# A change to a kernel

A Trainium2 kernel in raw Bass. Each change is traced through the code before it is run; then its result is given, and at the end why.

## The inputs

From the reference program:

~~~python
D_MODEL = 1024
BATCH = 1
SEQ = 256
DEPTH = 2
N_MIXERS = 2
D_FF = 2816
NORM_EPS = 1e-6
N_NORMS = 6
MACARON_WEIGHT = 0.5
GLA_HEADS = 4
GLA_DK = D_MODEL // 2
GLA_DV = D_MODEL
GLA_HK = GLA_DK // GLA_HEADS
GLA_HV = GLA_DV // GLA_HEADS
GLA_RANK = 16
GLA_GATE_NORMALIZER = 16.0
GLA_CHUNK = 64
GLA_IN = 2 * GLA_DK + 2 * GLA_DV + GLA_RANK
SSD_EXPAND = 2
SSD_DI = SSD_EXPAND * D_MODEL
SSD_HEADDIM = 64
SSD_HEADS = SSD_DI // SSD_HEADDIM
SSD_STATE = 128
SSD_GROUPS = 8
SSD_HPG = SSD_HEADS // SSD_GROUPS
SSD_CONV = 4
SSD_CHUNK = 64
SSD_CONV_DIM = SSD_DI + 2 * SSD_GROUPS * SSD_STATE
SSD_IN = SSD_DI + SSD_CONV_DIM + SSD_HEADS
kernel_name = 'hybrid_gla_ssd_macaron_sandwich'
_drawn_inputs = setup_inputs
def setup_inputs(seed: int = 0) -> dict:
    key = jax.random.key(seed)
    ks = jax.random.split(key, 20)
    f32 = jnp.float32
    n_gla = (DEPTH + 1) // 2
    n_ssd = DEPTH // 2
    def nrm(k, shape, scale):
        return jax.random.normal(k, shape, f32) * scale
    x = nrm(ks[0], (BATCH, SEQ, D_MODEL), 1.0)
    ffn_w_gate = nrm(ks[1], (DEPTH, 2, D_MODEL, D_FF), D_MODEL ** -0.5)
    ffn_w_up = nrm(ks[2], (DEPTH, 2, D_MODEL, D_FF), D_MODEL ** -0.5)
    ffn_w_down = nrm(ks[3], (DEPTH, 2, D_FF, D_MODEL), D_FF ** -0.5)
    norm_gain = 1.0 + nrm(ks[4], (DEPTH, N_NORMS, D_MODEL), 0.05)
    gla_w_in = nrm(ks[5], (n_gla, D_MODEL, GLA_IN), D_MODEL ** -0.5)
    gla_w_gk2 = nrm(ks[6], (n_gla, GLA_RANK, GLA_DK), GLA_RANK ** -0.5)
    gla_b_gk = nrm(ks[7], (n_gla, GLA_DK), 0.1)
    gla_norm = 1.0 + nrm(ks[8], (n_gla, GLA_DV), 0.05)
    gla_w_out = nrm(ks[9], (n_gla, GLA_DV, D_MODEL), GLA_DV ** -0.5)
    ssd_w_in = nrm(ks[10], (n_ssd, D_MODEL, SSD_IN), D_MODEL ** -0.5)
    ssd_conv_w = nrm(ks[11], (n_ssd, SSD_CONV, SSD_CONV_DIM), SSD_CONV ** -0.5)
    ssd_conv_b = nrm(ks[12], (n_ssd, SSD_CONV_DIM), 0.05)
    dt0 = jnp.exp(jax.random.uniform(ks[13], (n_ssd, SSD_HEADS), f32, math.log(1e-3), math.log(0.1)))
    ssd_dt_bias = dt0 + jnp.log(-jnp.expm1(-dt0))
    ssd_A_log = jnp.log(jax.random.uniform(ks[14], (n_ssd, SSD_HEADS), f32, 1.0, 16.0))
    ssd_D = 1.0 + nrm(ks[15], (n_ssd, SSD_HEADS), 0.1)
    ssd_norm = 1.0 + nrm(ks[16], (n_ssd, SSD_DI), 0.05)
    ssd_w_out = nrm(ks[17], (n_ssd, SSD_DI, D_MODEL), SSD_DI ** -0.5)
    return {'x': x, 'ffn_w_gate': ffn_w_gate, 'ffn_w_up': ffn_w_up, 'ffn_w_down': ffn_w_down,
            'norm_gain': norm_gain, 'gla_w_in': gla_w_in, 'gla_w_gk2': gla_w_gk2, 'gla_b_gk': gla_b_gk,
            'gla_norm': gla_norm, 'gla_w_out': gla_w_out, 'ssd_w_in': ssd_w_in, 'ssd_conv_w': ssd_conv_w,
            'ssd_conv_b': ssd_conv_b, 'ssd_dt_bias': ssd_dt_bias, 'ssd_A_log': ssd_A_log, 'ssd_D': ssd_D,
            'ssd_norm': ssd_norm, 'ssd_w_out': ssd_w_out}
def setup_inputs(seed=0):
    import zlib
    import numpy as np
    out = dict(_drawn_inputs(seed))
    spreads = {}
    factors = {}
    for name, (base, spread) in spreads.items():
        noise = np.random.default_rng([zlib.crc32(name.encode()), seed]).standard_normal(out[name].shape)
        drawn = base * np.exp(spread * noise) if base else spread * noise
        out[name] = __import__('jax').numpy.asarray(drawn.astype(out[name].dtype))
    for name, factor in factors.items():
        out[name] = (out[name] * factor).astype(out[name].dtype)
    return out
~~~

## The kernel

This version passes the check below. Parts that the changes do not touch are left out, as marked.

~~~python
from contextlib import ExitStack
import concourse.bass as bass
from concourse import mybir
ALU = mybir.AluOpType
ACT = mybir.ActivationFunctionType
F32 = mybir.dt.float32
F32R = mybir.dt.float32r
I32 = mybir.dt.int32
P = 128
T = 256
NT = T // P
D = 1024
# ... lines 13 to 16 left out
NF = D_FF // UW
# ... lines 18 to 40 left out
PAIRED = ("gla",)
def uses_in(kind, slot):
    if kind == "ffn":
        return (0, 0, NF - NF // 2, NF // 2)[slot]
    first = (-1, -1, 0, 0)[slot] if kind in PAIRED else 0
    return (GLA_H if kind == "gla" else SSD_G) + (0, 0, 1, -1)[slot] + first
# ... lines 47 to 90 left out
        self.before = self.base + self.k
# ... lines 92 to 95 left out
def trunk(nc, x, ffn_w_gate, ffn_w_up, ffn_w_down, norm_gain, gla_w_in, gla_w_gk2, gla_b_gk,
          gla_norm, gla_w_out, ssd_w_in, ssd_conv_w, ssd_conv_b, ssd_dt_bias, ssd_A_log, ssd_D,
          ssd_norm, ssd_w_out, out):
    with ExitStack() as ctx:
# ... lines 100 to 129 left out
        zr = sb("zr", [P, P], F32R)
# ... lines 131 to 145 left out
        ps = ctx.enter_context(nc.psum_tensor("ps", [P, 8, 512], F32))
# ... lines 147 to 158 left out
        A, B, C, E = 4, 5, 6, 7
# ... lines 160 to 190 left out
        p1_out, p2_out, p3_out = sem("p1_out"), sem("p2_out"), sem("p3_out")
# ... lines 192 to 199 left out
        def gain_row(j):
            return norm_gain.rearrange("l n d -> (l n) d")[j:j + 1, :].broadcast_to([P, D])
        block = ctx.enter_context(nc.Block())
        @block.sync
        def _(sp):
# ... lines 205 to 208 left out
            def load_cols(slot, w, col, count):
                dst = raw[:, slot, :].rearrange("p (k n) -> p k n", k=KD)
                src = cols(w, at(col))
                if count is not None:
                    sp.wait_ge(lo_done[slot], count)
# ... lines 214 to 216 left out
            def load_two(slot, w, col0, col1, count):
                dst = raw[:, slot, :].rearrange("p (k c n) -> p k c n", k=KD, c=2)
                starts = at(col0), at(col1)
                if count is not None:
                    sp.wait_ge(lo_done[slot], count)
                for c, col in enumerate(starts):
                    sp.dma_start(dst[:, :, c, :], cols(w, col, P)).then_inc(loaded[slot], 16)
            def load_rows(slot, w, row, count):
                dst = raw[:, slot, :].rearrange("p (j n) -> p j n", j=2)
                starts = at(row), at(row + P)
                if count is not None:
                    sp.wait_ge(lo_done[slot], count)
# ... lines 229 to 240 left out
            def load_first(ph, slot):
# ... lines 242 to 244 left out
                count = used_before(ph, slot)
# ... lines 246 to 256 left out
                count = count if count else None
                if slot == SLOT_P1:
                    load_cols(slot, ssd_w_in[0], DI, count)
                else:
                    load_two(slot, ssd_w_in[0], 2 * DI, 2 * DI + 1024, count)
# ... lines 262 to 265 left out
            for ph, (kind, layer, which) in enumerate(PHASES):
                n0 = first_use(ph)
                if kind == "ffn":
                    wg, wu, wd = (w[layer, which] for w in (ffn_w_gate, ffn_w_up, ffn_w_down))
                    units = gate_units_before(ph)
                    def load_down(u):
                        slot, use = down_use(u)
                        count = use + n0[slot]
                        load_rows(slot, wd, u * UW, count if count else None)
# ... lines 275 to 292 left out
                else:
# ... lines 294 to 305 left out
                    def used(g, slot):
                        count = g + n0[slot]
                        return None if isinstance(count, int) and count == 0 else count
                    def load_out(g):
                        slot, count = out_unit(g, n, n0)
                        fresh = isinstance(count, int) and count == 0
                        load_rows(slot, wo, g * UW, None if fresh else count)
# ... lines 313 to 337 left out
        def _(pool):
# ... lines 339 to 343 left out
            step(pool.memset(zr[:, :].bitcast(F32), 0.0))
# ... lines 345 to 350 left out
            for dst, src in (
# ... lines 352 to 356 left out
                    (hb[:, 0, :], ssd_A_log.broadcast_to([P, SSD_H])),
                    (hb[:, 1, :], ssd_D.broadcast_to([P, SSD_H])),
                    (hb[:, 2, :], ssd_dt_bias.broadcast_to([P, SSD_H])),
# ... lines 360 to 372 left out
            def side_products(g, proj, scan, outp):
# ... lines 374 to 377 left out
                def heads(ap, n):
                    return ap.rearrange("p t (h o) -> p t h o", o=1).broadcast_to([P, n, HPG, HD])
# ... lines 380 to 382 left out
                pool.tensor_tensor(out=by_head(xw)[:, 0], in0=by_head(xtok)[:, 0],
                                   in1=dtv[:, WST, 0, hs].rearrange("p (h o) -> p h o", o=1).broadcast_to([P, HPG, HD]),
# ... lines 385 to 389 left out
                for t in range(NT):
                    pool.tensor_tensor(out=by_head(dx)[:, t], in0=by_head(xtok)[:, t],
                                       in1=hb[:, 1, hs].rearrange("p (h o) -> p h o", o=1).broadcast_to([P, HPG, HD]),
                                       op=ALU.mult).then_inc(tok_mul, 1)
            for b in range(NPH):
# ... lines 395 to 397 left out
                if PHASES[b][0] == "ssd":
                    pool.wait_ge(cs_stored, 16)
                    for g in range(SSD_G):
                        rows = cs_rows[g * HPG:(g + 1) * HPG, :].rearrange("(o h) t -> o h t", o=1).broadcast_to([P, HPG, T])
# ... lines 402 to 411 left out
        def _(act):
            def hi(slot, count):
                act.wait_ge(loaded[slot], (count + 1) * 32)
                if not (isinstance(count, int) and count == 0):
                    act.wait_ge(tile_mm[slot], count * 2)
                act.activation(ws[:, slot, 0, :], raw[:, slot, :], ACT.Copy).then_inc(hi_done[slot], 1)
            def tiles_out(slot, count, banks, outs, done, scales=(1.0, 1.0)):
                for c in range(2):
                    act.wait_ge(tile_mm[slot], count * 2 + c + 1)
# ... lines 421 to 451 left out
            def gate_up_hi(unit, q, first=None):
# ... lines 453 to 460 left out
                if first is not None:
                    for s in range(2):
                        if used_before(first, s):
                            act.wait_ge(tile_mm[s], 2 * used_before(first, s))
# ... lines 465 to 518 left out
            def ffn(ph):
# ... lines 520 to 555 left out
                last = units + NF - 1
                hi(SLOT_DOWN[0], NF // 2 + n0[SLOT_DOWN[0]])
                same = starts_with_pair(ph + 1)
                if same:
                    for q in range(3):
                        gate_up_hi(last + 1, q)
                for t in range(NT):
                    gate(last, t, A)
                hT_high(hiddens + NF - 1, 0, 0)
                if same:
                    gate_up_hi(last + 1, 3)
                elif ph + 1 < NPH:
                    first_hi(ph + 1, SLOT_P1)
            def gla_start(ph, n0):
                unit = gate_units_before(ph)
                def pair_out(t):
# ... lines 572 to 575 left out
                    act.activation(vs[:, t, :], ps[:, t, UW:2 * UW], ACT.Copy, scale=R2[:, t:t + 1]).then_inc(p3_out, 1)
# ... lines 577 to 608 left out
            def ssd_start(n0):
# ... lines 610 to 634 left out
                tiles_out(SLOT_P3, n0[SLOT_P3], C, [zf[:, t, :] for t in range(2)], p3_out)
            def mixer(ph, kind, n):
# ... lines 637 to 640 left out
                def body(g, proj, scan, outp):
                    if not scan and not outp:
                        return
                    first = isinstance(g, int) and g == 1
                    if scan:
                        if not first:
# ... lines 647 to 650 left out
                        act.wait_ge(p3_out if ssd else p2_out, 2 * (g - 1 + G) + 2)
# ... lines 652 to 665 left out
                    if scan:
                        act.wait_ge(tok_T, g - 1 + G + 1)
                        if ssd:
                            if not first:
# ... lines 670 to 691 left out
                    if ssd and first:
# ... lines 693 to 716 left out
                    if proj:
                        tiles_out(SLOT_P3, g + n0[SLOT_P3], C, [(zf if ssd else vs)[:, t, :] for t in range(2)], p3_out,
# ... lines 719 to 735 left out
        def _(dve):
            step = Links(dve, dve_step)
            def lo(slot, count):
                dve.wait_ge(hi_done[slot], count + 1)
# ... lines 740 to 743 left out
            def rsqrt2(ss, width):
# ... lines 745 to 749 left out
                for _ in range(3):
# ... lines 751 to 756 left out
            def newton(y, mh, a, last):
                step(dve.scalar_tensor_tensor(out=a, in0=y, scalar=mh, in1=y, op0=ALU.mult, op1=ALU.mult))
                last(dve.scalar_tensor_tensor(out=y, in0=a, scalar=1.5, in1=y, op0=ALU.add, op1=ALU.mult))
# ... lines 760 to 865 left out
            def ffn(ph):
# ... lines 867 to 901 left out
                last = units + NF - 1
                lo(SLOT_DOWN[0], NF // 2 + n0[SLOT_DOWN[0]])
                same = starts_with_pair(ph + 1)
                if same:
                    for q in range(3):
                        gate_up_lo(last + 1, q)
# ... lines 908 to 910 left out
                if same:
                    gate_up_lo(last + 1, 3)
                elif ph + 1 < NPH:
                    lo(SLOT_P1, used_before(ph + 1, SLOT_P1))
            def gla_start(ph, n0):
# ... lines 916 to 943 left out
                dve.tensor_tensor(chunks(et), chunks(z), chunks(z)[:, :, CH // 2:CH // 2 + 1].broadcast_to([P, 16, CH]),
                                  ALU.subtract).then_inc(gla_dve, 1)
                dve.tensor_tensor(chunks(g16), chunks(z)[:, :, CH - 1:CH].broadcast_to([P, 16, CH]), chunks(z),
# ... lines 947 to 949 left out
            def decayed(g, count, which):
                dve.wait_ge(p1_out, count + 2)
# ... lines 952 to 968 left out
            def ssd_start(n0):
                v = [dtv[:, r, :, :] for r in range(8)]
                def over_t(ap):
                    return ap.rearrange("p (t h) -> p t h", t=1).broadcast_to([P, NT, SSD_H])
# ... lines 973 to 1004 left out
            def mixer(ph, kind, n):
# ... lines 1006 to 1011 left out
                def heads(ap, rows=P):
                    return ap.rearrange("p (h d) -> p h d", d=1).broadcast_to([rows, HPG, HD])
                def body(g, proj, scan, outp):
                    if not scan and not outp:
                        return
                    first = isinstance(g, int) and g == 1
# ... lines 1018 to 1034 left out
                    if scan:
                        if ssd:
# ... lines 1037 to 1040 left out
                            for t in range(NT):
                                dve.tensor_tensor(wm[:, t, :, :], decay[:, :, t, :],
                                                  cb[:, t, :].rearrange("p (h i) -> p h i", h=1).broadcast_to([P, HPG, P]),
# ... lines 1044 to 1046 left out
                        else:
                            mk = mask[:, :].rearrange("p (t i) -> p t i", t=1).broadcast_to([P, NT, CH])
# ... lines 1049 to 1076 left out
                    if scan:
                        if not first:
                            dve.wait_ge(yT_mm, g - 1 + G)
                        if ssd:
# ... lines 1081 to 1086 left out
                            dve.tensor_tensor(by_head(vs[:, 1, :]), by_head(ps[:, B, 0:256]), heads(dtv[:, CDEC, 1, hs]),
# ... lines 1088 to 1132 left out
                body(n + 1, False, False, True)
            dve.wait_ge(consts, CONST_EPS)
            boundary(0)
            dve.wait_ge(consts, CONST_ALL)
            for ph, (kind, layer, which) in enumerate(PHASES):
                if kind == "ffn":
                    ffn(ph)
                elif kind == "gla":
                    gla_start(ph, first_use(ph))
                    dve.wait_ge(gla_act, 7)
                    mixer(ph, kind, GLA_H)
                else:
                    ssd_start(first_use(ph))
                    mixer(ph, kind, SSD_G)
                boundary(ph + 1)
        @block.tensor
        def _(pe):
            def gate_up(k, t, bank):
                for a, b in ((0, 0), (0, 1), (1, 0)):
                    mm = pe.matmul(ps[:, bank + t, :].rearrange("p (s n) -> p s n", s=2), xT[:, k, a, t * P:(t + 1) * P],
                                   ws[:, 0:2, b, k * UW:(k + 1) * UW], start=(k == 0 and a + b == 0),
                                   stop=(k == KD - 1 and a == 1), skip_group_check=True)
                return mm
            def hidden_T(unit, t):
                pe.wait_ge(h_done, unit * 2 + t + 1)
                if not (isinstance(unit, int) and unit == 0):
                    pe.wait_ge(hT_ready, unit * 2 + t - 1)
                for j in range(2):
                    mm = pe.transpose(ps[:, C + t, j * P:(j + 1) * P], fm[:, 2 + t, j * P:(j + 1) * P], ident[:, :])
                mm.then_inc(hT_mm, 1)
            def down_half(slot, par, t, n, first=False, last=False):
                for j in range(2):
                    for a, b in ((0, 0), (0, 1), (1, 0)):
                        off = j * D + n * 512
                        mm = pe.matmul(ps[:, 2 * t + n, :], hT[:, par, j, a, t * P:(t + 1) * P], ws[:, slot, b, off:off + 512],
                                       start=(first and j + a + b == 0), stop=(last and j == 1 and a == 1),
                                       skip_group_check=True)
                if n == 1:
                    mm.then_inc(tile_mm[slot], 1)
                elif last:
                    mm.then_inc(y_half, 1)
            def x_transposed(b, t):
                if b > 0 and PHASES[b - 1][0] == "ffn":
                    pe.wait_ge(h_done, 2 * hidden_before(b))
                    pe.wait_ge(hT_ready, 2 * hidden_before(b))
                if t == 1:
                    pe.wait_ge(xT_lo, 16 * b + 8)
                src = xres if starts_with_pair(b) else NORMED
                for k in range(KD):
                    if b == 0:
                        pe.wait_ge(x_in[t], 16)
                    elif starts_with_pair(b):
                        pe.wait_ge(x_ready, 4 * (b - 1) + 2 * t + k // 4 + 1)
                    else:
                        pe.wait_ge(xn_ready, 4 * mixers_before(b) + 2 * t + k // 4 + 1)
                    mm = pe.transpose(ps[:, A + k // 2, (k % 2) * P:(k % 2 + 1) * P], src[:, t, k * P:(k + 1) * P], ident[:, :])
                    if k % 2 == 1:
                        mm.then_inc(xnT, 1)
            def feature_tiles(slot, banks, columns=(0, 1)):
                for c in columns:
                    for k in range(KD):
                        off = k * UW + c * P
                        for a, b in ((0, 0), (0, 1), (1, 0)):
                            mm = pe.matmul(ps[:, banks + c, 0:T], ws[:, slot, a, off:off + P], xT[:, k, b, :],
                                           start=(k == 0 and a + b == 0), stop=(k == KD - 1 and a == 1),
                                           skip_group_check=True)
                    mm.then_inc(tile_mm[slot], 1)
            def token_tiles(slot, banks, tiles=(0, 1)):
                for t in tiles:
                    for k in range(KD):
                        for a, b in ((0, 0), (0, 1), (1, 0)):
                            mm = pe.matmul(ps[:, banks + t, 0:UW], xT[:, k, a, t * P:(t + 1) * P],
                                           ws[:, slot, b, k * UW:(k + 1) * UW],
                                           start=(k == 0 and a + b == 0), stop=(k == KD - 1 and a == 1),
                                           skip_group_check=True)
                    mm.then_inc(tile_mm[slot], 1)
            def open_banks():
                zeros = zr[:, :].rearrange("p (o n) -> p o n", o=1).broadcast_to([P, 4, P])
                for b in range(4):
                    pe.matmul(ps[:, b, :].rearrange("p (o n) -> p o n", o=4), zr[:, :], zeros, start=True,
# ... lines 1213 to 1218 stand in the diff
                for t, k in order:
                    if t == 0 and k % 2 == 0:
                        pe.wait_ge(gu_lo, units * 4 + (k // 2 + 1))
                    pe.wait_ge(xT_lo, 16 * ph + 8 * t + k + 1)
                    mm = gate_up(k, t, 0)
                    if k == KD - 1:
                        mm.then_inc(gu_mm, 1)
                    elif t == 1 and k % 2 == 1:
                        mm.then_inc(gu_read, 1)
                    if ph > 0 and (t, k) == (0, KD - 2):
                        x_transposed(ph, 1)
                    if between is not None and (t, k) == (1, KD // 2 - 1):
                        between()
            def ffn(ph):
                units, hiddens = gate_units_before(ph), hidden_before(ph)
                n0 = first_use(ph)
                def sweep(u):
                    unit = u + units
                    for k in range(KD):
                        if k % 2 == 0:
                            pe.wait_ge(gu_lo, unit * 4 + (k // 2 + 1))
                        for t in range(NT):
                            if k == 0 and not (isinstance(u, int) and u == 1):
                                pe.wait_ge(h_done, u * 2 + (2 * hiddens + t - 1))
                            mm = gate_up(k, t, A)
                            if k == KD - 1:
                                mm.then_inc(gu_mm, 1)
                        if k % 2 == 1 and k < KD - 1:
                            mm.then_inc(gu_read, 1)
                        if isinstance(u, int) and u == 1 and k == 3:
                            for t in range(NT):
                                hidden_T(hiddens, t)
                def down_ready(unit, t, slot, count):
                    pe.wait_ge(lo_done[slot], count + 1)
                    pe.wait_ge(hT_ready, unit * 2 + t + 1)
                def body(u, slot, count, par, first=False):
                    sweep(u)
                    for t in range(NT):
                        down_ready(u + (hiddens - 1), t, slot, count)
                        if first and ph == 0 and t == 1:
                            pe.wait_ge(cols_done, 1)
                        for n in range(2):
                            down_half(slot, par, t, n, first)
                        if t == 0:
                            hidden_T(u + hiddens, 0)
                            hidden_T(u + hiddens, 1)
                first_pair(ph)
                if ph == 0:
                    pe.wait_ge(params_in, 16 * 11)
                    for a in range(2):
                        mm = pe.transpose(ps[:, 2, a * P:(a + 1) * P], prow[:, a, :], ident[:, :])
                    mm.then_inc(cols_T, 1)
                body(1, SLOT_DOWN[0], n0[SLOT_DOWN[0]], 0, True)
                with pe.Fori(1, NF // 2) as i:
                    body(i * 2, SLOT_DOWN[1], i + (n0[SLOT_DOWN[1]] - 1), 1)
                    body(i * 2 + 1, SLOT_DOWN[0], i + n0[SLOT_DOWN[0]], 0)
                last = hiddens + NF - 1
                odd, even = (SLOT_DOWN[1], NF // 2 - 1 + n0[SLOT_DOWN[1]]), (SLOT_DOWN[0], NF // 2 + n0[SLOT_DOWN[0]])
                sweep(NF - 1)
                down_ready(last - 1, 0, *odd)
                down_half(odd[0], 1, 0, 0)
                hidden_T(last, 0)
                down_half(odd[0], 1, 0, 1)
                hidden_T(last, 1)
                down_ready(last, 0, *even)
                down_half(even[0], 0, 0, 0, last=True)
                down_half(even[0], 0, 0, 1, last=True)
                down_ready(last - 1, 1, *odd)
                down_half(odd[0], 1, 1, 0)
                down_half(odd[0], 1, 1, 1)
                down_ready(last, 1, *even)
                down_half(even[0], 0, 1, 0, last=True)
                if starts_with_pair(ph + 1):
                    x_transposed(ph + 1, 0)
                down_half(even[0], 0, 1, 1, last=True)
            def small(width, ph):
                pe.wait_ge(xT_lo, 16 * (ph + 1))
                for k in range(KD):
                    for a, b in ((0, 0), (0, 1), (1, 0)):
                        mm = pe.matmul(ps[0:width, C, 0:T], sw[:, k, a, 0:width], xT[:, k, b, :],
                                       start=(k == 0 and a + b == 0), stop=(k == KD - 1 and a == 1),
                                       skip_group_check=True)
# ... lines 1301 to 1309 stand in the diff
                def low_rank():
                    pe.wait_ge(small_lo, 1)
                    small(GLA_RANK, ph)
                first_pair(ph, low_rank)
                pe.wait_ge(r_done, NT * ph + 2)
                for t in range(NT):
                    mm = pe.transpose(ps[0:GLA_RANK, E, t * P:(t + 1) * P], RPRE[t].broadcast_to([P, GLA_RANK]), ident[:, :])
                mm.then_inc(r_row, 1)
                split(SLOT_P3, n0[SLOT_P3])
                pe.wait_ge(post_read, 4 * ph)
                feature_tiles(SLOT_P3, 2, (0,))
                pe.wait_ge(lr_scaled, 1)
                pe.wait_ge(params_in, 16 * 11)
                for h in range(GLA_H):
                    mm = pe.matmul(ps[:, C + h // 2, (h % 2) * T:(h % 2 + 1) * T], wgk[:, h * P:(h + 1) * P], lrT,
                                   start=True, stop=True, skip_group_check=True)
                mm.then_inc(gla_mm, 1)
                feature_tiles(SLOT_P3, 2, (1,))
            def ssd_start(ph, n0):
                G = groups_before("ssd")
                both_transposed(ph, lambda t: None)
                open_banks()
                pe.wait_ge(small_lo, 2)
                small(SSD_H, ph)
                pe.wait_ge(small_out, 2)
                for t in range(NT):
                    mm = pe.transpose(ps[:, E, t * SSD_H:(t + 1) * SSD_H], dtT[:, t * P:(t + 1) * P], ident[0:SSD_H, 0:SSD_H])
                mm.then_inc(dt_T, 1)
                split(SLOT_P1, n0[SLOT_P1])
                feature_tiles(SLOT_P1, A)
                pe.wait_ge(consts, CONST_ALL)
                pe.wait_ge(ssd_dve, 2)
                for t in range(NT):
                    pe.matmul(ps[0:SSD_H, E, t * P:(t + 1) * P], dtv[:, DA, t, :], tri[:, :], start=True, stop=True,
                              skip_group_check=True)
                for o, lhs, t in ((0, tri[:, :], 0), (32, tri[:, :], 1), (64, ones[:, :], 0)):
                    mm = pe.matmul(ps[:, C, o:o + 32], lhs, dtv[:, DA, t, :], start=True, stop=True, skip_group_check=True)
                mm.then_inc(ssd_mm, 1)
                split(SLOT_P2, n0[SLOT_P2])
                pe.wait_ge(p1_out, 2 * G + 2)
                feature_tiles(SLOT_P2, A)
                split(SLOT_P3, n0[SLOT_P3])
                pe.wait_ge(ssd_dve, 3)
                pe.wait_ge(cs_copied, 1)
                token_tiles(SLOT_P3, C)
            def mixer(ph, kind, n):
                G = groups_before(kind)
                n0 = first_use(ph)
                ssd = kind == "ssd"
                def body(g, proj, scan, outp):
                    if not scan and not outp:
                        return
# ... lines 1362 to 1367 stand in the diff
                            pe.wait_ge(y_out, c0 - 2)
                        if scan:
                            pe.wait_ge(p2_out, c0)
                        feature_tiles(SLOT_P1, A)
                    def transpose_rows(bank):
                        pe.wait_ge(yn_done, 2 * (g - 2 + G) + 2)
                        for j in range(2):
                            for t in range(NT):
                                mm = pe.transpose(ps[:, bank, j * T + t * P:j * T + (t + 1) * P],
                                                  yn[:, t, j * P:(j + 1) * P], ident[:, :])
                        mm.then_inc(yT_mm, 1)
                    def add_output(o, tiles=(0, 1), last=False):
                        slot, count = out_unit(o, n, n0)
                        split(slot, count)
                        pe.wait_ge(yT_lo, 2 * (o + G) + 2)
                        par = 1 if isinstance(o, int) and o == n - 1 else 0
                        for t in tiles:
                            down_half(slot, par, t, 0, last=last)
                            if last and t == 1:
                                x_transposed(ph + 1, 0)
                            down_half(slot, par, t, 1, last=last)
# ... lines 1389 to 1396 stand in the diff
                            if ssd:
                                for j in range(2):
                                    o = (2 * t + j) * P
                                    mm = pe.transpose(ps[:, E, o:o + P], fm[:, j, t * P:(t + 1) * P], ident[:, :])
                            else:
                                mm = pe.transpose(ps[:, E, t * P:(t + 1) * P], fm[:, 3, t * P:(t + 1) * P], ident[:, :])
                        mm.then_inc(tok_T, 1)
                    if proj:
                        split(SLOT_P2, g + n0[SLOT_P2])
                        pe.wait_ge(p1_out, c0 + 2)
                        if ssd:
                            feature_tiles(SLOT_P2, A)
                        else:
                            token_tiles(SLOT_P2, A)
                        if first and not ssd:
                            open_banks()
                    if scan:
                        if outp and proj:
                            pe.wait_ge(yT_lo, 2 * (g - 2 + G) + 2)
                        pe.wait_ge(feat_done, 4 * (g - 1 + G) + 4)
                        if ssd:
                            pe.transpose(ps[:, C, 0:P], fm[:, 2, 0:P], ident[:, :])
                            for t in range(NT):
                                i = slice(t * P, (t + 1) * P)
                                mm = pe.matmul(ps[:, C, P + t * P:2 * P + t * P], fm[:, 2, i], fm[:, 3, i], start=True,
                                               stop=True, skip_group_check=True)
                        for c in range(0 if ssd else 4):
                            i, o = slice(c * CH, (c + 1) * CH), (c // 2) * CH
                            r = slice((c % 2) * CH, (c % 2 + 1) * CH)
                            mm = pe.matmul(ps[r, C, o:o + CH], fm[:, 1, i], fm[:, 0, i], start=True, stop=True,
                                           skip_group_check=True)
                        mm.then_inc(e_mm, 1)
                    if outp and proj:
                        add_output(g - 2)
                    elif last:
                        add_output(n - 1, (0,), True)
# ... lines 1433 to 1439 stand in the diff
                            pe.wait_ge(e_out, g)
                        if not ssd:
                            pe.wait_ge(w_done, 2 * (g - 1 + G) + 2)
                        if ssd:
                            pe.wait_ge(tok_mul, 4 * (g - 1) + 2)
                        if proj:
                            pe.wait_ge(p2_out, c0 + 2)
                        if ssd:
                            pe.matmul(ps[:, E, 0:256], bcb[:, 0:P], xw[:, 0, :], start=True, stop=True,
                                      skip_group_check=True).then_inc(upd_mm, 1)
                            pe.wait_ge(w_done, 2 * (g - 1 + G) + 2)
                        for c, (bank, o) in () if ssd else ((0, (E, 0)), (2, (E, 256)), (1, (C, 0))):
                            r, t = slice((c % 2) * CH, (c % 2 + 1) * CH), c // 2
                            mm = pe.matmul(ps[:, bank, o:o + 256], xw[r, t, 0:P], vs[r, t, :], start=True, stop=True,
                                           skip_group_check=True)
                            if c:
                                mm.then_inc(upd_mm, 1)
                        if not proj:
                            pe.wait_ge(yT_lo, 2 * (g - 2 + G) + 2)
                        if ssd:
                            for t in range(NT):
                                for h in range(HPG):
                                    o = t * 256 + h * HD
                                    mm = pe.matmul(ps[:, A, o:o + HD], wm[:, t, h, :], xdt[:, t, h * HD:(h + 1) * HD],
                                                   start=True, stop=True, skip_group_check=True)
                            mm.then_inc(in_mm, 1)
                            pe.wait_ge(state_done, 3 * G + g)
                            pe.matmul(ps[:, B, 0:256], fm[:, 3, P:2 * P], st[:, 0, :], start=True, stop=True,
                                      skip_group_check=True).then_inc(off_mm, 1)
                        else:
                            for c in range(4):
                                r, t = slice((c % 2) * CH, (c % 2 + 1) * CH), c // 2
                                pe.matmul(ps[r, A + t, 0:256], wm[r, t, 0, 0:CH], vs[r, t, :], start=True, stop=(c == 0),
                                          skip_group_check=True)
                            for c in range(1, 4):
                                pe.wait_ge(state_done, 3 * (g - 1 + G) + c)
                                r, t = slice((c % 2) * CH, (c % 2 + 1) * CH), c // 2
                                mm = pe.matmul(ps[r, A + t, 0:256], fm[:, 2, c * CH:(c + 1) * CH], st[:, c - 1, :], start=False,
                                               stop=True, skip_group_check=True)
                            mm.then_inc(off_mm, 1)
                    if scan and not proj:
                        add_output(n - 2, (0,))
                    if proj:
                        split(SLOT_P3, g + n0[SLOT_P3])
                        if scan:
                            pe.wait_ge(state_done, 3 * G + g if ssd else 3 * (g - 1 + G) + 3)
                        token_tiles(SLOT_P3, C)
                pipeline(pe, n, body)
            def warm(count):
                zeros = zr[:, :].rearrange("p (o n) -> p o n", o=1).broadcast_to([P, 4, P])
                for _ in range(count):
                    pe.matmul(ps[:, 0, :].rearrange("p (o n) -> p o n", o=4), zr[:, :], zeros, start=True, stop=True,
                              skip_group_check=True)
            pe.wait_ge(consts, CONST_IDENT + 1)
            warm(5)
            pe.wait_ge(grow_in, 16)
            pe.transpose(ps[:, 3, 0:12 * KD], grow, ident[0:12 * KD, 0:12 * KD]).then_inc(gains_T, 1)
            for t in range(NT):
                x_transposed(0, t)
                warm(5)
            for ph, (kind, layer, which) in enumerate(PHASES):
                if kind == "ffn":
                    ffn(ph)
                else:
                    n0 = first_use(ph)
                    if kind == "gla":
                        gla_start(ph, n0)
                        mixer(ph, kind, GLA_H)
                    else:
                        ssd_start(ph, n0)
                        mixer(ph, kind, SSD_G)
_INS = ["x", "ffn_w_gate", "ffn_w_up", "ffn_w_down", "norm_gain", "gla_w_in", "gla_w_gk2", "gla_b_gk", "gla_norm",
        "gla_w_out", "ssd_w_in", "ssd_conv_w", "ssd_conv_b", "ssd_dt_bias", "ssd_A_log", "ssd_D", "ssd_norm",
        "ssd_w_out"]
def kernel(**inputs):
    import numpy as np
    import concourse.bacc as bacc
    from concourse.bass_utils import run_bass_kernel_spmd
    nc = bacc.Bacc("TRN2", target_bir_lowering=False, num_devices=1, dynamic_dma_scratch_size=4096)
    arrays, args = {}, []
# ... lines 1520 to 1527 left out
~~~

## The check

Each version is built for the chip and then run in the instruction-level simulator with its race detector on. The run must end, and the outputs must be finite and agree with the reference within bounds. A version can fail by a data race, a semaphore race, a deadlock, NaN or inf, wrong values, a read of memory that it has not written, or a refusal by the build. The simulator fills memory that was never written with NaN and refuses most reads of bytes that still belong to an earlier tile.

## Change 1, to the kernel above

~~~diff
--- before.py
+++ after.py
@@ -1213,6 +1213,11 @@
                               stop=False, skip_group_check=True)
             def split(slot, count):
                 pe.wait_ge(lo_done[slot], count + 1)
+            def busy(count):
+                zeros = zr[:, :].rearrange("p (o n) -> p o n", o=1).broadcast_to([P, 2, P])
+                for _ in range(count):
+                    pe.matmul(ps[:, B, 256:512].rearrange("p (o n) -> p o n", o=2), zr[:, :], zeros, start=True, stop=True,
+                              skip_group_check=True)
             def first_pair(ph, between=None):
                 units = gate_units_before(ph)
                 order = [(t, k) for t in range(NT) for k in range(KD)] if ph else [(t, k) for k in range(KD) for t in range(NT)]
@@ -1301,9 +1306,11 @@
                 mm.then_inc(small_mm, 1)
             def both_transposed(ph, between):
                 x_transposed(ph, 0)
+                busy(38)
                 pe.wait_ge(xT_lo, 16 * ph + 8)
                 between(0)
                 x_transposed(ph, 1)
+                busy(14)
                 pe.wait_ge(xT_lo, 16 * ph + 16)
                 between(1)
             def gla_start(ph, n0):
@@ -1362,6 +1369,8 @@
                     first = isinstance(g, int) and g == 1
                     last = not proj and not scan
                     c0 = g * 2 + 2 * G
+                    if first and ssd:
+                        busy(28)
                     if proj:
                         split(SLOT_P1, g + n0[SLOT_P1])
                         if scan and not first:
@@ -1389,8 +1398,14 @@
                     if outp and (proj or not scan):
                         if scan:
                             pe.wait_ge(p3_out, c0)
+                        if last:
+                            busy(18 if ssd else 28)
                         transpose_rows(C)
+                        if last:
+                            busy(14)
                     if scan:
+                        if first and not ssd:
+                            busy(60)
                         pe.wait_ge(feat_done, 4 * (g - 1 + G) + (2 if ssd else 4))
                         pe.wait_ge(p3_out, 2 * (g - 1 + G) + 2)
                         for t in range(NT):
@@ -1433,7 +1448,10 @@
                         add_output(n - 2, (1,))
                         add_output(n - 1, (1,), True)
                     if scan and not proj:
+                        if ssd:
+                            busy(34)
                         transpose_rows(A)
+                        busy(22 if ssd else 12)
                     if scan:
                         pe.wait_ge(tok_out, g - 1 + G + 1)
                         if ssd:
~~~

### Trace

1. The diff, hunk by hunk.
- Hunk 1 adds `busy(count)`: zero matmuls from `zr` into `ps[:, B, 256:512]`, bank 5, upper half, `start=True, stop=True`, no wait and no increment.
- Hunk 2, `both_transposed`: `busy(38)` after the t=0 transposes, `busy(14)` after the t=1 transposes.
- Hunk 3, mixer body, first SSD trip: `busy(28)` at its head.
- Hunk 4: around the last `transpose_rows(C)`, `busy(18 if ssd else 28)` and `busy(14)`; on the first GLA trip, `busy(60)`.
- Hunk 5, `scan and not proj`: `busy(34)` for SSD before `transpose_rows(A)`, then `busy(22 if ssd else 12)`.
No semaphore, SBUF buffer or shape of old code changes.

2. Are the new operands legal? `zr` is `[P, P]` in F32R. `zeros` views it as `[P, 1, P]` and broadcasts to `[P, 2, P]`, 256 moving columns. The output 256:512 splits as o=2, n=128, also `[P, 2, 128]`. It is fp32, inside one 2 KiB bank, and 256 is at most 512. `warm` issues the same form with o=4. `B` is 5 in the enclosing scope, and `busy` is defined before any call.

3. Is `zr` written before `busy` reads it? The Pool does `step(pool.memset(zr[:, :].bitcast(F32), 0.0))`. The PE does `pe.wait_ge(consts, CONST_IDENT + 1)` and then `warm(5)`, which already reads all of `zr`. Every `busy` comes later on that in-order queue, so it needs no fresh wait for `zr`. The constant's definition is left out.

4. Which PE instructions write bank 5?
- `x_transposed`: `A + k // 2` with k=2,3 gives bank 5, columns 0:128 and 128:256.
- `feature_tiles(slot, A)`: c=1, columns 0:T = 0:256.
- `token_tiles(SLOT_P2, A)`: t=1, columns 0:UW. `load_cols` and the pair layout of two 256-column halves in 512 give UW=256, so 0:256.
- SSD off-diagonal: `ps[:, B, 0:256]`. GLA outputs: `A + t`, t=1, 0:256.
- FFN `gate_up(k, t, A)`, t=1: all 512 columns.
- `transpose_rows(A)` fills bank 4 only: j*T + t*P reaches 384, plus 128 is 512. `transpose_rows(C)` fills bank 6.
Only the FFN sweep puts data in columns 256:512 of bank 5.

5. Could a reader of that FFN data still be running at the first `busy(38)`? SSD is not in `PAIRED`. `both_transposed(ph, ...)` starts with `x_transposed(ph, 0)`. Its predecessor is an FFN, so it first does `pe.wait_ge(h_done, 2 * hidden_before(b))` and the matching `hT_ready` wait. `h_done` is what `sweep` also trusts before it overwrites all 512 columns of `A + t`. Therefore the gate/up readers have finished bank 5 before `busy(38)`. The lines that increment it are left out, but this use in `sweep` fixes its meaning.

6. GLA does not call `both_transposed`. Its pair starts during the FFN end through `x_transposed(ph + 1, 0)`, with the same `h_done` wait. The first GLA `busy(60)` stands much later, after `first_pair`, `gla_start` and the g=1 projections. No FFN reader remains.

7. Does `busy` destroy transposed x that ACT/DVE are copying? After `x_transposed(ph, 0)`, bank 5 holds k=2,3 in 0:256, and `xnT` has been raised. `busy(38)` writes 256:512 while those copies may still run. The bytes are disjoint. Transpose t=1 waits for `xT_lo` at `16 * b + 8`, as before; `busy(14)` then touches the same upper half.

8. Disjoint bytes do not close the bank question. The Trainium skill's PSUM page says that TensorE writing one bank and quadrant while ScalarE or VectorE reads it collides even at disjoint columns. Here nothing orders `busy(38)` against the readers of `ps[:, B, 0:256]`. On silicon that is a hazard. Whether the simulator's detector works by bytes or by bank is the open risk. The printed old lines give no overlap of this kind to settle it: `x_transposed` increments only after both halves of a bank, and GLA increments only at c=2 for the two halves of E.

9. Does `start=True` break a sum? It clears written bits over all of bank 5. Banks 0..3 hold the long sums of `down_half` and `open_banks`, so they are untouched. In bank 5, `feature_tiles` and `token_tiles` finish their k=0..7 chains inside one call, with no `busy` inside. The GLA output group goes from `start=True` for c=2,3 to `start=False` for c=2,3 without a `busy` between. Bits cleared later leave data readable, since the PSUM page says bits are cleared and not data.

10. SSD first trip, g=1. `ssd_start` ended with `feature_tiles(SLOT_P2, A)` and `token_tiles(SLOT_P3, C)`. ACT may be reading bank 5, 0:256, for `p2_out`. `busy(28)` writes 256:512: no shared byte. `feature_tiles(SLOT_P1, A)` afterwards keeps its `p2_out` wait at c0.

11. GLA first trip: P1 and P2 of g=1 have gone to banks 4 and 5, columns 0:256, and `open_banks()` to 0..3. `busy(60)` again has the upper half to itself. `tok_T` and the E transposes keep `feat_done` and `p3_out` before them.

12. Trip n (`scan and not proj`). Before the `busy(34)`, the last sums go to banks 0,1 by `add_output(n - 2, (0,))` only later; no open bank 5 group exists. The earlier P2 result in bank 5 ends at 256. After `transpose_rows(A)`, `busy(22)` or `busy(12)` precedes the in-chunk and off matmuls, which start fresh and use bank 5 only in 0:256.

13. Trip n+1 (`last`). The bank 5 output of trip n is in 0:256 and may still be under reading by DVE, for example `by_head(ps[:, B, 0:256])`. `busy(18)` or `busy(28)` misses those bytes; `busy(14)` follows `transpose_rows(C)`. `x_transposed(ph + 1, 0)` comes later inside `add_output(..., last=True)`, writing 0:256.

14. Can the new matmuls cause a hang or semaphore race? They have no `wait_ge` and no `then_inc`. All totals (`tile_mm`, `xnT`, `yT_mm`) stay as they were. `then_inc` remains on each producer's own matmul: `busy` never rebinds an `mm` in its callers. A delay of the PE alone cannot break a counted wait.

15. Are the guards Python values? `first` checks `isinstance(g, int)`, `last = not proj and not scan` and `ssd` are plain bools. Nothing is placed in a loop on a register's value.

16. Next FFN: `first_pair` uses banks 0,1, and sweep(1) rewrites banks 4,5 with `start=(k == 0 and a + b == 0)`. The zeros from `busy` are overwritten in the same PE queue; the PSUM page says matmuls land in issue order. No reader ever takes 256:512 in between on the printed lines.

17. Weighing: no certain fault in bytes, values, counts or operands. The riskiest access is `busy(38)` in bank 5 beside the reads of the transposed x. The slice `256:512` closes it by bytes, with the `h_done` wait behind it, though not by bank. Forecast: it passes, with a bank-level race report as the main alternative.

Verdict before the run: it passes the check (chance of passing: 77 in 100).

### Result

The version failed with a data race.

~~~text
PsumBankConflict: PSUM bank conflict (core 0): Activation READ(ps) and the earlier PE WRITE(ps) both use PSUM bank 5, partitions 0-31, and nothing orders them: the earlier instruction is PE instruction #1120 and engine Activation is only synchronized with PE instructions through #1060.
Prior Instruction I-5299 :  PE Matmult out=[dt.float32@ps_set+2816:[[4096, 128], [1, 256]]] in=[dt.float32r@zr_set:[[128, 128], [0, 2], [1, 128]], dt.float32r@zr_set:[[128, 128], [1, 128]]] start_tensor_calc=True stop_tensor_calc=True tile_size=(128, 128) tile_position=(0, 0) 
Current Instruction I-1103 : ACT Activation wait:S[tile_mm0]>=2 out=[dt.float32@ca_set+256:[[1024, 128], [1, 256]]] in=[dt.float32@ps_set+2560:[[4096, 128], [1, 256]], 0, 1, 0] func=ActivationFunctionType.Copy  update:S[p1_out]++1
~~~

## Trying a fix

Step 8 names the bank hazard, but for `busy(38)`. The message shows it on the first GLA trip. ACT reads `ps_set+2560`, bank 5 columns 0:256, after `tile_mm0` >= 2, the second tile of `feature_tiles(SLOT_P1, A)`. ACT knows PE through #1060; `busy(60)` follows those tiles directly, and 1060 + 60 = 1120, the PE write at +2816. The PE waits for `p1_out` only later. The line at fault is the bank 5 output in `busy`, shared by every call. One repair is to use a bank without live readers. Bank 0 is PE-only from `open_banks` to the final sums, provided that zeros are added with `start=False`. Before `busy(60)`, `p2_out` is already awaited; the `vs` read of banks 0 and 1 increments `p3_out`.

~~~diff
--- before.py
+++ after.py
@@ -1217,5 +1217,5 @@
                 zeros = zr[:, :].rearrange("p (o n) -> p o n", o=1).broadcast_to([P, 2, P])
                 for _ in range(count):
-                    pe.matmul(ps[:, B, 256:512].rearrange("p (o n) -> p o n", o=2), zr[:, :], zeros, start=True, stop=True,
+                    pe.matmul(ps[:, 0, 256:512].rearrange("p (o n) -> p o n", o=2), zr[:, :], zeros, start=False, stop=False,
                               skip_group_check=True)
             def first_pair(ph, between=None):
@@ -1406,4 +1406,5 @@
                     if scan:
                         if first and not ssd:
+                            pe.wait_ge(p3_out, 2 * (g - 1 + G) + 2)
                             busy(60)
                         pe.wait_ge(feat_done, 4 * (g - 1 + G) + (2 if ssd else 4))
~~~

Every `busy` leaves bank 5. In open sums it adds zero and keeps the written bits. In `both_transposed`, the `xn_ready` waits for t=0 likely cover all readers of bank 0, and `open_banks` restarts it afterwards. The added `p3_out` wait repeats one that follows anyway, so it adds no deadlock. The main risk is a left-out reader of bank 0 in `pair_out` or in the norm between phases that these waits do not cover. Chance of passing: 86 in 100.

The patched version passed the check.

The run confirms that with bank 0 and the `p3_out` wait the reported pair and every later `busy` pass; the patched version was not run on a chip. The patch cures the fault and keeps every `busy` call and count. Neither hunk was tested alone. That `p2_out` and `xn_ready` cover all readers of bank 0 rests on left-out lines.

## Why change 1 failed

By the Trainium skill's PSUM page, a TensorE write and a ScalarE read overlapping in one bank and quadrant collide even at disjoint columns. The page reports the collision error and mostly wrong data for such readers if they overlap in time, which this back-to-back order makes likely (not run). Before the change, the next PE write to bank 5, in `token_tiles(SLOT_P2, A)`, stood behind `pe.wait_ge(p1_out, c0 + 2)`.

The trace in hindsight. The forecast before the run of the change was wrong. Step 8 stated the deciding rule and that "nothing orders" the accesses, then left it as an open question of bytes or bank, and step 17 let the slice close it. The check's text does not say whether its detector works by bytes or by bank, so nothing printed supported closing the question by bytes, and the skill's bank rule should have decided the forecast.

Step 11 is false: "P1 and P2 of g=1 have gone to banks 4 and 5". In the printed body, `split(SLOT_P2, g + n0[SLOT_P2])` stands after the `tok_T` block, hence after `busy(60)`. Its claim that `open_banks()` has already gone to banks 0..3 is false too: that call follows `token_tiles(SLOT_P2, A)`. Step 6 makes the same mistake when it puts `busy(60)` after "the g=1 projections"; only P1 precedes it. Following that order would have found the reported pair; step 8 had named only `busy(38)`.

Step 10 again lets disjoint bytes close the bank question, for `busy(28)` with "no shared byte"; step 7 does so for `busy(38)`, and step 13 for `busy(18)` and `busy(28)`. These are likely further conflicts of the same kind (not run).

Step 12 closes `busy(34)` by columns too, and it names the wrong contents of bank 5. On the SSD path the matmul into `ps[:, B, 0:256]` of trip n-1 has already replaced the P2 result, and DVE reads that output. The `yn_done` wait in `transpose_rows(A)` comes only after `busy(34)`, and whether an earlier wait covers those reads rests on left-out lines. Its "start fresh" is also false for GLA's off matmuls, which use `start=False` and add to the in-chunk products; no `busy` stands between the two.

To carry over. When filler matmuls are added to a PSUM bank, check every ScalarE or VectorE access to that bank and partition quadrant for an ordering wait; unused columns of a bank in use are not a safe target.
